# A change to a kernel

A Trainium2 kernel in Tile. Each change is traced through the code before it is run; then its result is given, and at the end why.

## The inputs

From the reference program:

~~~python
D_MODEL = 1024
BATCH = 1
SEQ = 256
DEPTH = 2
ATTN_HEADS = 8
ATTN_KV_HEADS = 2
ATTN_HEAD_DIM = D_MODEL // ATTN_HEADS
ATTN_WIDTH = ATTN_HEADS * ATTN_HEAD_DIM
ATTN_KV_WIDTH = ATTN_KV_HEADS * ATTN_HEAD_DIM
ATTN_ROT_DIM = ATTN_HEAD_DIM // 4
IDX_HEADS = 8
IDX_DIM = 64
IDX_ROT_DIM = IDX_DIM // 4
INDEX_TOPK = 256
Q_BLOCK = 128
ROPE_THETA = 500000.0
GDN_HEADS = 8
GDN_DK = 128
GDN_DV = 128
GDN_QK_WIDTH = GDN_HEADS * GDN_DK
GDN_WIDTH = GDN_HEADS * GDN_DV
GDN_QKV_WIDTH = 2 * GDN_QK_WIDTH + GDN_WIDTH
CONV_K = 4
CHUNK = 64
N_BRANCH = 2
NORM_EPS = 1e-6
IN_SPLITS = [
    ATTN_WIDTH,
    ATTN_KV_WIDTH,
    ATTN_KV_WIDTH,
    ATTN_WIDTH,
    IDX_HEADS * IDX_DIM,
    IDX_DIM,
    IDX_HEADS,
    GDN_QKV_WIDTH,
    GDN_WIDTH,
    GDN_HEADS,
    GDN_HEADS,
    N_BRANCH * D_MODEL,
]
IN_COLS = sum(IN_SPLITS)
IN_SPLIT_IDX = [sum(IN_SPLITS[:i + 1]) for i in range(len(IN_SPLITS) - 1)]
N_MIXERS = 4
HEADS_PER_GROUP = 4
NSA_HEADS = HEADS_PER_GROUP
def setup_inputs(seed=0):
    out = dict(first_inputs(seed))
    for name, value in second_inputs(seed + 1).items():
        if name != "x":
            out[name + "_2"] = value
    return out
def setup_inputs(seed=0):
    import zlib
    import numpy as np
    out = dict(_drawn_inputs(seed))
    spreads = {}
    factors = {'gdn_norm_gain': 2.714,
     'nsa_qk_gain_2': 4.113,
     'diff_qk_gain_2': 3.167,
     'gla_norm_2': 3.37,
     'hgrn_norm_2': 3.337,
     'ple_norm_2': 38.636,
     'diff_lambda_2': 4.219,
     'diff_norm_2': 5.619,
     'norm_ffn_2': 3.002}
    for name, (base, spread) in spreads.items():
        noise = np.random.default_rng([zlib.crc32(name.encode()), seed]).standard_normal(out[name].shape)
        drawn = base * np.exp(spread * noise) if base else spread * noise
        out[name] = __import__('jax').numpy.asarray(drawn.astype(out[name].dtype))
    for name, factor in factors.items():
        out[name] = (out[name] * factor).astype(out[name].dtype)
    return out
~~~

## The kernel

This version passes the check below. Parts that the changes do not touch are left out, as marked.

~~~python
import itertools
import math
from contextlib import ExitStack, contextmanager
import numpy as np
import concourse.bass as bass
import concourse.tile as tile
from concourse import mybir
F32 = mybir.dt.float32
F32R = mybir.dt.float32r
BF = mybir.dt.bfloat16
I32 = mybir.dt.int32
U32 = mybir.dt.uint32
# ... lines 13 to 15 left out
PSUM = bass.MemoryType.PSUM
T, D, P = 256, 1024, 128
KD = D // P
# ... lines 19 to 21 left out
def _consts():
# ... lines 23 to 30 left out
    groups = [
        [("ident", (k == m)), lv[8], lv[16], lv[32], lv[64], ("ntri", np.where(m <= k, 0.0, NEG))],
        [("freq", np.broadcast_to(np.concatenate([fa, fi])[None], (P, 24))), ("triu", (k <= m)), ("sl", (k > m)),
# ... lines 34 to 40 left out
    for g, parts in enumerate(groups):
        at = 0
# ... lines 43 to 45 left out
        out.append(np.concatenate([np.asarray(v).astype(np.float32) for _, v in parts], axis=1))
# ... lines 47 to 52 left out
def staggered(items, stages, lag=1):
    n = len(items)
    st = [None] * n
    for i in range(n + lag):
        if i < n:
            st[i] = stages[0](*items[i])
        if i >= lag:
            r = st[i - lag]
            for f in stages[1:]:
                r = f(r, *items[i - lag])
def interleave(*gens):
    gens = list(gens)
    while gens:
        for g in list(gens):
            if next(g, gens) is gens:
# ... lines 68 to 71 left out
def after(k, instructions):
    with ExitStack() as es:
        for i in instructions:
            es.enter_context(k.tc.issue_after(i.ins))
        yield
def raw_tile(k, shape, name="raw"):
    k.nraw += 1
    pool, tag = k.raws[k.nraw % len(k.raws)]
    return pool.tile(shape, F32, tag=tag, name=name)
def load_w(k, srcs, ncol, kb=KD, name="raw"):
    raw = raw_tile(k, [P, kb, ncol], name)
    c = 0
    for src in srcs if isinstance(srcs, (list, tuple)) else [srcs]:
        n = src.shape[1]
        with after(k, k.hold):
            k.last_load = k.nc.sync.dma_start(raw[:, :, c : c + n], src.rearrange("(k p) c -> p k c", p=P))
        c += n
    return raw
def split_tiles(k, shape, name):
    k.nspl += 1
    pool = k.spls[k.nspl % len(k.spls)]
    return pool.tile(shape, F32R, tag="wh", name=name + "hi"), pool.tile(shape, F32R, tag="wl", name=name + "lo")
def split(k, raw_view, shape, room=None):
    nc = k.nc
    if room:
        hi, lo = (room(shape) for _ in range(2))
# ... lines 98 to 108 left out
def loads(k, src, ncol, nk=KD, kload=4):
    for k0 in range(0, nk, kload):
        rows = slice(k0 * P, (k0 + kload) * P)
        yield load_w(k, [q[rows] for q in src] if isinstance(src, list) else src[rows], ncol, kload)
def chunks(k, src, ncol, nk=KD, kload=4, ksub=2, room=None, nroom=4, raws=None):
    for k0, raw in zip(range(0, nk, kload), raws or loads(k, src, ncol, nk, kload)):
        for k1 in range(0, kload, ksub):
            if room and (k0 + k1) // ksub < nroom:
                with after(k, k.last_T):
                    w = zip(*[split(k, raw[:, k1 + j, :], [P, ncol], room) for j in range(ksub)])
            else:
                w = [[t[:, j, :] for j in range(ksub)]
                     for t in split(k, raw[:, k1 : k1 + ksub, :], [P, ksub, ncol])]
            yield k0 + k1, list(w)
def ahead(k, src, ncol, n=2):
    g = chunks(k, src, ncol)
    return itertools.chain([next(g) for _ in range(n)], g)
def proj_tok(k, src, ncol, hl, evac, kload=4, ksub=2, pre=None, lag=1, room=None, nroom=4):
    nc = k.nc
    hi, lo = hl
    nk = hi.shape[1]
    ps = [k.pmm.tile([P, 512], F32, tag="mm", name=f"pt{tt}")[:, :ncol] for tt in range(2)]
    def go(tt, k0, w):
        sl = slice(tt * P, (tt + 1) * P)
        for j in range(ksub):
            kk = k0 + j
            k.last_mm = mm3(nc, ps[tt], hi[:, kk, sl], lo[:, kk, sl], w[0][j], w[1][j], kk == 0, kk == nk - 1)
    late = []
    for c in pre or chunks(k, src, ncol, nk, kload, ksub, room, nroom):
        go(0, *c)
        late.append(c)
        if len(late) > lag:
            go(1, *late.pop(0))
    evac(0, ps[0])
    for c in late:
        go(1, *c)
    evac(1, ps[1])
def mm_ch(nc, o, wh, wl, hi, lo, sl=slice(0, T)):
    for kk in range(KD):
        r = mm3(nc, o[:, sl], wh[:, kk, :], wl[:, kk, :], hi[:, kk, sl], lo[:, kk, sl], kk == 0, kk == KD - 1)
    return r
def proj_ch_steps(k, src, ncol, hl, evac, lw=256):
    nc = k.nc
    hi, lo = hl
    for l0 in range(0, ncol, lw):
        n = min(lw, ncol - l0)
        raw = load_w(k, src[:, l0 : l0 + n], n)
        ps = k.pmm.tile([P, 512], F32, tag="mm", name="pc")
        done = []
        for c0 in range(0, n, P):
            w = min(P, n - c0)
            wh, wl = split(k, raw[:, :, c0 : c0 + w], [P, KD, w])
# ... lines 161 to 165 left out
        yield
# ... lines 167 to 173 left out
def sumsq(k, ss, tt, j, x, junk):
    k.nc.scalar.activation(junk, x, AF.Square, scale=D**-0.5, accum_out=ss[:, tt, j : j + 1])
# ... lines 176 to 181 left out
def next_gain(k):
    if k.gains:
        k.gain = k.nrm.tile([P, D], F32, tag="gain", name="gain", bufs=1)
        k.nc.sync.dma_start(k.gain, k.gains.pop(0).partition_broadcast(P))
def tile_T(k, hl, src, tt, qs=(0, 1)):
    nc = k.nc
    hi, lo = hl
    sl = slice(tt * P, (tt + 1) * P)
    for q in qs:
        pool, tag, bufs = ((k.pmm, "mm", None), (k.pmx, "gd", 2))[tt]
# ... lines 192 to 195 left out
        h = hi[:, 4 * q : 4 * q + 4, sl]
        act = nc.scalar.copy(h, pt)
        dve = nc.vector.tensor_sub(lo[:, 4 * q : 4 * q + 4, sl], pt, h)
        k.last_T = k.last_T[-2:] + [act, dve]
def new_T(k):
    return [k.xt.tile([P, KD, T], F32R, tag="x" + n, name="x" + n) for n in "hl"]
def norm_T(k, xn=None, between=None, n=2):
    nc = k.nc
    hl = new_T(k)
    if xn is None:
        xn = k.wraw.tile([P, 2, D], F32, tag="raw", name="xn")
    for tt in range(2):
        r = rms(k, k.ss, tt)
        for h in halves(D):
            nc.vector.scalar_tensor_tensor(xn[:, tt, h], k.x[:, tt, h], r, k.gain[:, h], op0=ALU.mult, op1=ALU.mult)
        with ExitStack() as es:
            if between and tt:
                next(between)
                es.enter_context(k.tc.issue_after(k.last_mm.ins))
            tile_T(k, hl, xn[:, tt], tt)
    if between and n > 1:
        with k.tc.issue_after(k.last_mm.ins):
            interleave(between)
    next_gain(k)
    return hl
def gain_T(k, xn):
    nc = k.nc
    hl = new_T(k)
    for tt in range(2):
        for q, h in enumerate(halves(D)):
            nc.vector.tensor_tensor(xn[:, tt, h], k.x[:, tt, h], k.gain[:, h], op=ALU.mult)
            tile_T(k, hl, xn[:, tt], tt, (q,))
# ... lines 228 to 234 stand in the diff
def final_norm_T(k, ss1, ss3):
    nc = k.nc
    hl = new_T(k)
    xn = k.wraw.tile([P, 2, D], F32, tag="raw", name="xn")
    r1s = []
    for tt in range(2):
        r1 = rms(k, ss1, tt)
        q = k.nrm.tile([P, 1], F32, tag="fq", name="fq")
        nc.vector.tensor_mul(q, r1, r1)
        s3 = k.nrm.tile([P, 1], F32, tag="fs", name="fs")
        nc.vector.tensor_add(s3, ss3[:, tt, 0:1], ss3[:, tt, 1:2])
        nc.vector.scalar_tensor_tensor(s3, s3, q, k.eps, op0=ALU.mult, op1=ALU.add)
        r2 = k.nrm.tile([P, 1], F32, tag="nr", name="nr", bufs=4)
        k.last_pool = powm(k, r2, s3, -0.5)
        nc.vector.tensor_mul(r2, r2, r1)
        for h in halves(D):
            nc.vector.scalar_tensor_tensor(xn[:, tt, h], k.x[:, tt, h], r2, k.gain[:, h], op0=ALU.mult, op1=ALU.mult)
        tile_T(k, hl, xn[:, tt], tt)
        r1s.append(r1)
    with k.tc.issue_after(k.last_pool.ins):
        for tt in range(2):
# ... lines 256 to 267 left out
def setup(k, a):
# ... lines 269 to 271 left out
    k.x = cp.tile([P, 2, D], F32, name="x")
    for tt in range(2):
        for h in halves(D):
# ... lines 275 to 289 left out
    for tt in range(2):
        for j, h in enumerate(halves(D)):
            sumsq(k, k.ss, tt, j, k.x[:, tt, h], k.pmm.tile([P, 512], F32, tag="mm", name="junk"))
    k.pk = [packed(k, a, 0)]
def packed(k, a, l):
    nc = k.nc
    raw = k.nrm.tile([P, P], F32, tag="pkraw", name="pkraw", bufs=1)
    nc.sync.dma_start(raw[0:96], a["conv_w"][l].rearrange("k (b c) -> (k b) c", c=P))
    pt = k.pmm.tile([P, 512], F32, tag="mm", name="pkt")[:, :96]
    nc.tensor.transpose(pt, raw[:96], k.ident[:96, :96])
# ... lines 300 to 312 left out
def rope_setup(k, a):
    nc = k.nc
    cp = k.const
    with k.tc.tile_pool(name="rope", bufs=1) as sp:
# ... lines 317 to 321 left out
        for tt in range(2):
# ... lines 323 to 332 left out
        rest = 2 * math.pi
        sh = 8
        pieces = []
        for _ in range(3):
            c = math.floor(rest * 2.0**sh) / 2.0**sh
            pieces.append(c)
            rest -= c
            sh += 11
        pieces.append(rest)
# ... lines 342 to 368 left out
def block1_layer(k, a, l, hl, pre):
# ... lines 370 to 372 left out
    sm, big, un, one = k.b1pools
    if True:
        def bigt(name):
            return big.tile([P, 2048], F32, tag="big", name=name)
        def pst(name):
            return k.pmx.tile([P, 512], F32, tag="mx", bufs=3, name=name)
        def gdt(name):
            return k.pmx.tile([P, 512], F32, tag="gd", name=name)
# ... lines 381 to 390 left out
        proj_tok(k, None, 512, hl, ev_qi, pre=pre)
# ... lines 392 to 425 left out
        def conv(cb, ps):
# ... lines 427 to 432 left out
            th = sm.tile([P, T], F32, tag="w1", name="th", bufs=6)
            nc.scalar.activation(th, acc, AF.Tanh, scale=0.5)
            return acc, th
        def silu2(out, acc, th):
            nc.vector.scalar_tensor_tensor(out, th, 1.0, acc, op0=ALU.add, op1=ALU.mult)
        def ev_qk(kind, dst):
            def ev(cb, ps):
                h = cb
                acc, th = conv(cb + (8 if kind == "k" else 0), ps)
                silu2(dst[:, h, :], acc, th)
                sq = sm.tile([P, T], F32, tag="w1", name="sq", bufs=6)
                nc.gpsimd.tensor_tensor(sq, dst[:, h, :], dst[:, h, :], op=ALU.mult)
                for tt in range(2):
                    nc.tensor.matmul(rss[kind][:, tt, h : h + 1], sq[:, tt * P : (tt + 1) * P], k.ones,
                                     start=True, stop=True)
            return ev
        def conv_steps(c0, ev):
            return proj_ch_steps(k, w[:, c0 : c0 + 1024], 1024, hl, ev)
# ... lines 451 to 467 left out
        for tt in range(2):
# ... lines 469 to 498 left out
        nc.tensor.matmul(gp[:, 16:24], c["sl"], g[:, 0, :], start=True, stop=True)
# ... lines 500 to 519 left out
        def inverse(tt, U):
            sl = slice(tt * P, (tt + 1) * P)
# ... lines 522 to 533 left out
            yield
            for u in U:
                kkp = v4(gdt("kk"))
                u.at = un.tile(bc, F32, tag="at", name="at")
                for h, hh in enumerate(u.hs):
                    nc.tensor.matmul(kkp[:, h, :], kc[:, hh, sl], kc[:, hh, sl], start=True, stop=True)
# ... lines 540 to 549 left out
            yield
# ... lines 551 to 564 left out
            yield
# ... lines 566 to 571 left out
            for s in (8, 16):
                ev = lambda ap: ap.rearrange("p h (b two s) -> p h b two s", two=2, s=s)
                cv = lambda ap: ap.rearrange("p h (b s) -> p h b s", s=s)
                yield
                for u in U:
# ... lines 577 to 579 left out
                    nc.gpsimd.memset(ev(u.V)[:, :, :, 1, :], 0.0)
                yield
                for u in U:
# ... lines 583 to 586 left out
                    nc.scalar.copy(cv(u.X), ev(xp)[:, :, :, 0, :])
                yield
                for u in U:
# ... lines 590 to 592 left out
                    nc.scalar.copy(ev(u.V)[:, :, :, 0, :], cv(vp))
                yield
                for u in U:
# ... lines 596 to 599 left out
                    yo4 = ev(u.Y)[:, :, :, 1, :]
                    nc.vector.tensor_sub(yo4, yo4, cv(up))
            for s in (32, 64):
                prs = [(slice(b, b + s), slice(b + s, b + 2 * s)) for b in range(0, P, 2 * s)]
                yield
                for u in U:
                    xp = v4(gdt("xp"))
                    u.X = un.tile([P, 4, 64], F32, tag="X", name="X")
                    for ev_, _ in prs:
                        for h in range(4):
                            nc.tensor.matmul(xp[ev_, h, :s], u.Y[ev_, h, ev_], k.ident[ev_, ev_], start=True, stop=True)
                    for ev_, _ in prs:
                        nc.scalar.copy(u.X[ev_, :, :s], xp[ev_, :, :s])
                yield
                for u in U:
# ... lines 615 to 619 left out
                    for _, od_ in prs:
                        nc.scalar.copy(u.V[od_, :, :s], vp[od_, :, :s])
                yield
# ... lines 623 to 630 left out
            yield
        def outputs(tt, U):
            sl = slice(tt * P, (tt + 1) * P)
            col = lambda t_, hh: t_[:, tt * 8 + hh : tt * 8 + hh + 1]
            for u in U:
                kqp = v4(gdt("kq"))
                for h, hh in enumerate(u.hs):
                    nc.tensor.matmul(kqp[:, h, :], kc[:, hh, sl], qc[:, hh, sl], start=True, stop=True)
                nc.vector.tensor_tensor(u.d, u.d, kqp, op=ALU.mult)
            yield
            for u in U:
                if tt == 1:
                    ks = v4(gdt("ks"))
                    ng = un.tile(bc, F32, tag="C", name="ng")
                    for h, hh in enumerate(u.hs):
                        nc.tensor.matmul(ks[:, h, :], kc[:, hh, sl], St[:, hh, :], start=True, stop=True)
# ... lines 647 to 650 left out
            yield
# ... lines 652 to 658 left out
            yield
# ... lines 660 to 665 left out
            yield
# ... lines 667 to 672 left out
            yield
            for u in U:
                if tt == 1:
# ... lines 676 to 678 left out
                    for h, hh in enumerate(u.hs):
                        nc.tensor.matmul(qs[:, h, :], qc[:, hh, sl], St[:, hh, :], start=True, stop=True)
# ... lines 681 to 683 left out
            yield
        U = [units(), units()]
        interleave(inverse(0, U[0]))
        def ev_v(cb, ps):
            acc, th = conv(cb + 16, ps)
            silu2(th, acc, th)
            pt = pst("vtp")
            for tt in range(2):
                nc.tensor.transpose(pt[:, tt * P : (tt + 1) * P], th[:, tt * P : (tt + 1) * P], k.ident)
# ... lines 693 to 695 left out
        def ev_z(b, j):
            def ev(tt, ps):
                th = sm.tile([P, 512], F32, tag="w2", name="gth", bufs=2)
                nc.scalar.activation(th, ps, AF.Tanh, scale=0.5)
                o = G[b][:, tt, j * 512 : (j + 1) * 512]
                nc.vector.scalar_tensor_tensor(o, th, 1.0, ps, op0=ALU.add, op1=ALU.mult)
                if b == 0:
                    v = oaf[:, tt, j * 512 : (j + 1) * 512]
                    nc.gpsimd.tensor_tensor(v, v, o, op=ALU.mult)
            return ev
        def ev_g(b, j):
            def ev(tt, ps):
                th = sm.tile([P, 512], F32, tag="w2", name="gth", bufs=2)
                nc.scalar.activation(th, ps, AF.Tanh, scale=0.5)
                o = (oaf if b == 0 else k.x)[:, tt, j * 512 : (j + 1) * 512]
                nc.vector.scalar_tensor_tensor(o, th, 1.0, o, op0=ALU.add, op1=ALU.mult)
                if b == 1:
                    v = o.rearrange("p (h d) -> p h d", h=4)
                    nc.gpsimd.tensor_tensor(v, v, k.gng[l][:, None, :].to_broadcast([P, 4, P]), op=ALU.mult)
            return ev
        def gate(b, j):
            proj_tok(k, w[:, 7256 + b * 1024 + j * 512 : 7256 + b * 1024 + (j + 1) * 512], 512, hl, ev_g(b, j))
        def zed(b, j):
            c0 = (1536, 6216)[b] + j * 512
            proj_tok(k, w[:, c0 : c0 + 512], 512, hl, ev_z(b, j))
        G = [None, k.x]
        other = [(zed, 0), (zed, 1), (gate, 0), (gate, 1)]
        for i, _ in enumerate(itertools.chain(conv_steps(3144, ev_qk("q", qc)), conv_steps(5192, ev_v))):
# ... lines 724 to 740 left out
        for tt in range(2):
# ... lines 742 to 760 left out
            for _ in range(8):
# ... lines 762 to 773 left out
        def ev_qa(hg):
            def ev(tt, ps):
                qt = sm.tile([P, 512], F32, tag="w2", name="qa", bufs=2)
                nc.scalar.copy(qt, ps)
                rope(k, nc.gpsimd, sm, qt, 4, P, 16, tt, 0)
                pt = pst("qat")
                for m in range(4):
                    nc.tensor.transpose(pt[:, m * P : (m + 1) * P], qt[:, m * P : (m + 1) * P], k.ident)
                nc.scalar.copy(qaT[:, hg * 4 : hg * 4 + 4, tt * P : (tt + 1) * P],
                               pt.rearrange("p (m t) -> p m t", m=4))
            return ev
# ... lines 785 to 793 left out
        proj_tok(k, w[:, 1024:1536], 512, hl, ev_kv)
        for hg in range(2):
            proj_tok(k, w[:, hg * 512 : (hg + 1) * 512], 512, hl, ev_qa(hg))
        oa = bigt("oa").rearrange("p (t h d) -> p t h d", t=2, h=8)
        sc = P**-0.5
        def at_a(tt, hp):
# ... lines 800 to 806 left out
            mx = sm.tile([P, 2], F32, tag="mx", name="mx", bufs=3)
            nc.vector.tensor_reduce(mx, lp[:, :, :S], axis=AX.X, op=ALU.max)
            nc.vector.tensor_scalar(mx, mx, -sc, None, op0=ALU.mult)
            su = sm.tile([P, 2], F32, tag="su", name="su", bufs=3)
            pr = sm.tile([P, 2, T], F32, tag="p2", name="pr", bufs=3)
            for j in range(2):
                nc.scalar.activation(pr[:, j, :S], lp[:, j, :S], AF.Exp, scale=sc, bias=mx[:, j : j + 1],
# ... lines 814 to 845 left out
        if l == 1:
            fg = bigt("fg")[:, :D]
            nc.sync.dma_start(fg, a["final_gain"].partition_broadcast(P))
        k.after = k.last_split
        ml = [big.tile([P, KD, T], F32R, tag="big", name="m" + n) for n in "hl"]
        wo = a["w_out"][l]
        pre = ahead(k, wo[:, :512], 512)
        left = iter([(un, t) for t in ("d", "at", "C", "V", "Y", "ut", "d") for _ in range(2)] + [(sm, "w2")] * 2)
        def room(shape):
            pool, tag = next(left)
# ... lines 856 to 876 left out
        def ev_o(j):
            def ev(tt, ps):
                js = slice(j * 512, (j + 1) * 512)
                o = k.x[:, tt, js]
                if l == 0:
                    nc.vector.tensor_add(o, xr[:, tt, js], ps)
                    sumsq(k, ss1, tt, j, o, ps)
                else:
                    r = xr[:, tt, js]
                    nc.vector.tensor_add(r, r, ps)
                    sumsq(k, ss1, tt, j, r, ps)
                    nc.vector.tensor_mul(o, r, fg[:, js])
                    sumsq(k, k.ss, tt, j, o, ps)
            return ev
        proj_tok(k, None, 512, ml, ev_o(0), pre=pre)
        proj_tok(k, wo[:, 512:], 512, ml, ev_o(1), lag=4, room=room)
        if l == 0:
            pre = qi_ahead(k, a, 1)
            hl = norm_T(k)
            nc.gpsimd.dma_start(k.xd[1], k.x)
            return hl, pre
        pre = dqk_ahead(k, a, 0)
        return final_norm_T(k, ss1, k.ss), pre
def setup_b1(k, a, es):
    nc = k.nc
    xs = es.enter_context(k.tc.tile_pool(name="xdram", bufs=1, space=bass.MemoryType.DRAM))
    k.xd = [a["x"].rearrange("o (t p) d -> p (o t) d", p=P), xs.tile([P, 2, D], F32, name="xd")]
# ... lines 904 to 911 left out
def open_pools(k, es, raw_bufs=4, spl_bufs=3):
    tc = k.tc
    k.const = es.enter_context(tc.tile_pool(name="const", bufs=1))
    k.pmm = es.enter_context(tc.tile_pool(name="pmm", bufs=3, space=PSUM))
    k.pmx = es.enter_context(tc.tile_pool(name="pmx", bufs=2, space=PSUM))
    k.wraw = es.enter_context(tc.tile_pool(name="wraw", bufs=raw_bufs))
    k.wspl = es.enter_context(tc.tile_pool(name="wspl", bufs=spl_bufs))
    k.xt = es.enter_context(tc.tile_pool(name="xt", bufs=1))
    k.nrm = es.enter_context(tc.tile_pool(name="nrm", bufs=2))
    k.nsplit = 0
    k.spls = [k.wspl]
    k.nspl = -1
    k.nraw = 0
    k.last_T = []
    k.hold = []
    k.raws = [(k.wraw, "raw")]
# ... lines 928 to 943 left out
        r.on = cp.tile([P, 3, 64], F32, name=f"on{l}")
# ... lines 945 to 956 left out
def prepare_b2(k):
    nc = k.nc
    cp = k.const
    pt = k.pmm.tile([P, 512], F32, tag="mm", name="pct")[:, :70]
# ... lines 961 to 964 left out
    mx = cp.tile([P, 2], F32, name="lbm")
    ee = cp.tile([P, 4], F32, name="lbe")
    nc.vector.tensor_tensor(mx, lb[:, 0:2], lb[:, 2:4], op=ALU.max)
    for i in range(2):
        nc.vector.tensor_sub(ee[:, 2 * i : 2 * i + 2], lb[:, 2 * i : 2 * i + 2], mx)
    nc.scalar.activation(ee, ee, AF.Exp)
    nc.vector.tensor_add(mx, ee[:, 0:2], ee[:, 2:4])
    nc.vector.reciprocal(mx, mx)
    for i in range(2):
        nc.vector.tensor_mul(ee[:, 2 * i : 2 * i + 2], ee[:, 2 * i : 2 * i + 2], mx)
# ... lines 975 to 977 left out
    nc.vector.tensor_add(mx, ee[:, 0:2], ee[:, 2:4])
    nc.vector.tensor_sub(k.lb[:, 2:4], mx, ee[:, 0:2])
# ... lines 980 to 1000 left out
def block2_mixers(k, a, l, hl, pre):
# ... lines 1002 to 1006 left out
    with ExitStack() as es:
        sm = es.enter_context(tc.tile_pool(name=f"b2s{l}", bufs=2))
        one = es.enter_context(tc.tile_pool(name=f"b2o{l}", bufs=1))
        def pst(name):
            return k.pmx.tile([P, 512], F32, tag="mx", bufs=3, name=name)
        def gdt(name):
            return k.pmx.tile([P, 512], F32, tag="gd", name=name)
# ... lines 1014 to 1017 left out
        mix = one.tile([P, 2, D], F32, name="mix")
# ... lines 1019 to 1041 left out
        proj_tok(k, None, 512, hl, ev_dqk, pre=pre)
        if l == 0:
            with after(k, k.last_T):
# ... lines 1045 to 1054 left out
        proj_tok(k, w[:, 0:512], 512, hl, ev_n)
        proj_tok(k, [w[:, 512:652], w[:, 1164:1420]], 396, hl, ev_nd)
        nr = one.tile([P, 2, 6], F32, name="nr")
        for tt in range(2):
# ... lines 1059 to 1070 left out
        for tt in range(2):
# ... lines 1072 to 1084 left out
            sl = slice(tt * P, (tt + 1) * P)
            nc.scalar.copy(qT[:, :, sl], pt[:, :256].rearrange("p (m t) -> p m t", m=2))
            nc.scalar.copy(kTs[:, sl], pt[:, 256:384])
            nc.scalar.copy(kTw[:, sl], pt[:, 384:512])
# ... lines 1089 to 1092 left out
        def compressed():
# ... lines 1094 to 1105 left out
            BT = [n2("BT").rearrange("p (m n) -> p m n", m=16) for _ in range(2)]
# ... lines 1107 to 1119 left out
            yield
            for j in range(2):
                hp = gdt("hp")[:, :256]
                raws = [load_w(k, a["nsa_cmp_w1_2"][l, j, q * 1024 : (q + 1) * 1024, :], 256) for q in range(2)]
                for m in range(16):
                    nc.tensor.matmul(hp[32 * (m % 4) : 32 * (m % 4) + 32], BT[j][:, m], raws[m // 8][:, m % 8, :],
# ... lines 1126 to 1128 left out
                yield
# ... lines 1130 to 1132 left out
                th = n2("cth")[:, :32].rearrange("p (b n) -> p b n", b=2)
                nc.scalar.activation(th, ht, AF.Tanh, scale=0.5)
                nc.vector.scalar_tensor_tensor(th, th, 1.0, ht, op0=ALU.add, op1=ALU.mult)
                nc.vector.tensor_scalar(hid[:, j], th[:, :, :15], 0.5, None, op0=ALU.mult)
                yield
# ... lines 1138 to 1158 left out
            yield
# ... lines 1160 to 1164 left out
            yield
# ... lines 1166 to 1182 left out
            yield
# ... lines 1184 to 1196 left out
            yield
# ... lines 1198 to 1203 left out
        def softmax_map(lp, S, n, sc, name):
            mx = sm.tile([P, n], F32, tag="mx", name="mx", bufs=8)
            nc.vector.tensor_reduce(mx, lp, axis=AX.X, op=ALU.max)
            nc.vector.tensor_scalar(mx, mx, -sc, None, op0=ALU.mult)
            su = sm.tile([P, n], F32, tag="su", name="su", bufs=12)
            pr = n2(name).rearrange("p (n s) -> p n s", n=n)
            for j in range(n):
                nc.scalar.activation(pr[:, j, :S], lp[:, j, :], AF.Exp, scale=sc, bias=mx[:, j : j + 1],
# ... lines 1212 to 1221 left out
        def nsa_a(kind, tt, m):
            S = P * (tt + 1)
            sl = slice(tt * P, (tt + 1) * P)
            lps = [pst(f"nl{j}").rearrange("p (n s) -> p n s", n=2) for j in range(2)]
            for n, kT in enumerate((kTs, kTw)):
                for j in range(2):
                    rows = slice(64 * j, 64 * j + 64)
                    nc.tensor.matmul(lps[j][:, n, :S], qT[rows, m, sl], kT[rows, :S], start=True, stop=False)
# ... lines 1230 to 1253 left out
        def diff_a(kind, tt, par):
            S = P * (tt + 1)
            sl = slice(tt * P, (tt + 1) * P)
            lps = [pst(f"dl{cc}").rearrange("p (n s) -> p n s", n=2) for cc in range(2)]
            for n in range(2):
                for cc in range(2):
                    rows = slice(32 * (2 * par + cc), 32 * (2 * par + cc) + 32)
                    nc.tensor.matmul(lps[cc][:, n, :S], dT[rows, n, sl], dT[rows, 2 + n, :S], start=True, stop=False)
# ... lines 1262 to 1297 left out
        next(comp)
# ... lines 1299 to 1331 left out
        proj_tok(k, w[:, 1676:1948], 272, hl, ev_vr, kload=4, ksub=4)
        pt = k.pmm.tile([P, 512], F32, tag="mm", name="glt")
        for tt in range(2):
# ... lines 1335 to 1339 left out
        gp = k.pmm.tile([P, 512], F32, tag="mm", name="gp")[:, :T]
# ... lines 1341 to 1350 left out
        last, tc.cur_priority = tc.cur_priority, first
        for _ in comp:
            pass
        first, tc.cur_priority = tc.cur_priority, last
# ... lines 1355 to 1362 left out
        for tt in range(2):
            sl = slice(tt * P, (tt + 1) * P)
            nc.tensor.matmul(dgp[:, tt, 0:4], pgk[:, 0, sl], c["bd32"], start=True, stop=True)
            for cb in range(2):
                nc.tensor.matmul(dgp[:, tt, 4 + 2 * cb : 6 + 2 * cb], pgk[:, 1 + cb, sl], c["bd64"],
# ... lines 1368 to 1370 left out
        for tt in range(2):
# ... lines 1372 to 1383 left out
        for i, s in enumerate(LEVELS):
# ... lines 1385 to 1410 left out
            for tt in range(2):
                sl = slice(tt * P, (tt + 1) * P)
                hs = slice(tt * 64, (tt + 1) * 64)
                nc.tensor.matmul(pg[:, tt], Kt[:, 0, sl], Qg[:, :, hs], start=True, stop=True)
                for cb in range(2):
                    nc.tensor.matmul(ph[:, tt, 2 * cb : 2 * cb + 2], Kt[:, 1 + cb, sl], Qh[:, cb, :, hs],
# ... lines 1417 to 1430 left out
        last = lambda n: b4[:, :, n, 63:64].to_broadcast([P, 3, 64])
        nc.vector.tensor_tensor(E4[:, :, 1, :], last(1), b4[:, :, 1, :], op=ALU.subtract)
        nc.vector.tensor_tensor(E4[:, :, 0, :], last(0), b4[:, :, 0, :], op=ALU.subtract)
        nc.vector.tensor_tensor(E4[:, :, 0, :], E4[:, :, 0, :], last(1), op=ALU.add)
        nc.vector.tensor_copy(E4[:, :, 2, :], b4[:, :, 2, :])
        nc.vector.tensor_tensor(E4[:, :, 3, :], b4[:, :, 3, :], last(2), op=ALU.add)
# ... lines 1437 to 1449 left out
        last, tc.cur_priority = tc.cur_priority, first
# ... lines 1451 to 1455 left out
        tc.cur_priority = last
        def silu2(out, ps, n):
            th = w2("sth")[:, :n]
            nc.scalar.activation(th, ps, AF.Tanh, scale=0.5)
            nc.vector.scalar_tensor_tensor(out, th, 1.0, ps, op0=ALU.add, op1=ALU.mult)
# ... lines 1461 to 1463 left out
        proj_tok(k, w[:, 1948:2204], 256, hl, lambda tt, ps: silu2(og[:, tt, 0, :], ps, 256), kload=8, ksub=4)
        proj_tok(k, w[:, 2716:3228], 512, hl, ev_rio)
# ... lines 1466 to 1468 left out
        pre = ahead(k, wo[:, :512], 512)
        for tt in range(2):
# ... lines 1471 to 1490 left out
        def ev_o(j):
            def ev(tt, ps):
                o = k.x[:, tt, j * 512 : (j + 1) * 512]
                nc.vector.tensor_add(o, o, ps)
                sumsq(k, k.ss, tt, j, o, ps)
            return ev
        proj_tok(k, None, 512, ml, ev_o(0), pre=pre)
        raws = list(loads(k, wo[:, 512:], 512))
        setup = ple_setup(k, a, l)
        next(setup)
        left = iter([t[:, h] for t in (k.lvl.tile([P, n], F32R, tag=tag, name="left")
                                       for tag, n in (("AT", 2 * D), ("qbg", D), ("qbh", D)))
                     for h in halves(t.shape[1])])
        def room(shape):
            t = next(left, None)
            if t is None:
# ... lines 1507 to 1511 left out
        proj_tok(k, None, 512, ml, ev_o(1), lag=4, pre=chunks(k, None, 512, room=room, raws=raws))
# ... lines 1513 to 1516 left out
def ple_setup(k, a, l):
    nc = k.nc
    pr = raw_tile(k, [P, 2, 256], "ple_p")
    nc.sync.dma_start(pr, a["p_2"][l, 0].rearrange("(t p) d -> p t d", p=P))
    raw = load_w(k, a["ple_w_proj_2"][l], D, 2)
    k.ple_load = k.last_load
    ph = k.wspl.tile([P, 2, T], F32R, tag="wh", name="ple_h")
    pl = k.wspl.tile([P, 2, T], F32R, tag="wl", name="ple_l")
    pt = k.pmm.tile([P, 512], F32, tag="mm", name="plet").rearrange("p (a b) -> p a b", a=2)
    for j in range(2):
        for tt in range(2):
            nc.tensor.transpose(pt[:, j, tt * P : (tt + 1) * P], pr[:, tt, j * P : (j + 1) * P], k.ident)
    nc.scalar.copy(ph, pt)
    nc.vector.tensor_sub(pl, pt, ph)
    gp, k.gp_every = k.gp_every, 1
    ws = [[[t[:, i, :] for i in range(2)] for t in split(k, raw[:, :, h], [P, 2, 512])] for h in halves(D)]
    k.gp_every = gp
    def ev(h):
        return lambda tt, ps: nc.scalar.activation(k.pp[:, tt, h], ps, AF.Copy, scale=0.5)
    for h, w in zip(halves(D), ws):
        yield
# ... lines 1538 to 1549 stand in the diff
        def f(tt, ps):
            th = sm.tile([P, 512], F32, tag="h", name="pth")
            nc.scalar.activation(th, ps, AF.Tanh, scale=rs[tt])
# ... lines 1553 to 1567 stand in the diff
        k.pp = one.tile([P, 2, D], F32, name="ple_pp")
        wg, wu, wd = a["ffn_w_gate_2"][0], a["ffn_w_up_2"][0], a["ffn_w_down_2"][0]
        def room(shape):
            return sm.tile(shape, F32R, tag="room", name="wr", bufs=16)
        def down(tt, fb, hh, hl_, ds):
            ts = slice(tt * P, (tt + 1) * P)
            for j in range(2):
                k.last_mm = mm3(nc, acc[tt][j], hh[:, ts], hl_[:, ts], *ds[j], fb == 0, fb == F // P - 1)
        NF = F // P
        prev = []
        for f0 in range(0, F, 256):
            rg = load_w(k, wg[:, f0 : f0 + 256], 256)
            ru = load_w(k, wu[:, f0 : f0 + 256], 256)
            if f0 == 0:
                pre = [split(k, r[:, :, :P], [P, KD, P]) for r in (rg, ru)]
                hi, lo = norm_T(k, between=setup)
                acc = [[k.pmx.tile([P, 512], F32, tag=("mx", "gd")[tt], bufs=(3, 2)[tt], name=f"fa{tt}{j}")
                        for j in range(2)] for tt in range(2)]
            rd = load_w(k, wd[f0 : f0 + 256, :], D, 2)
            for b in range(2):
                cs = slice(b * P, (b + 1) * P)
                gu = k.pmm.tile([P, 512], F32, tag="mm", name="gu")
                for i, r in enumerate((rg, ru)):
                    ws = split(k, r[:, :, cs], [P, KD, P]) if f0 or b else pre[i]
                    mm_ch(nc, gu[:, i * T : (i + 1) * T], *ws, hi, lo)
                th = sm.tile([P, T], F32, tag="fth", name="fth", bufs=3)
                nc.scalar.activation(th, gu[:, :T], AF.Tanh, scale=0.5)
                nc.vector.scalar_tensor_tensor(th, th, 1.0, gu[:, :T], op0=ALU.add, op1=ALU.mult)
                nc.vector.scalar_tensor_tensor(th, th, 0.5, gu[:, T:], op0=ALU.mult, op1=ALU.mult)
                hh = sm.tile([P, T], F32R, tag="fh", name="hh", bufs=3)
                hl_ = sm.tile([P, T], F32R, tag="fl", name="hl", bufs=3)
                nc.scalar.copy(hh, th)
                nc.gpsimd.tensor_sub(hl_, th, hh)
                fb = f0 // P + b
                prev.append((fb, hh, hl_, rd[:, b, :]))
                if 0 < fb < NF - 2 or fb == NF - 1:
                    pb, ph, pl, dw = prev.pop(0)
                    dh, dl = split(k, dw, [P, D])
                    for tt in range(2):
                        down(tt, pb, ph, pl, [(dh[:, h], dl[:, h]) for h in halves(D)])
        new_ss(k)
        last = [(fb, hh, hl_, [split(k, dw[:, h], [P, 512], room) for h in halves(D)]) for fb, hh, hl_, dw in prev]
        for tt in range(2):
            with tc.issue_after(k.last_mm.ins):
                for q in last:
# ... lines 1613 to 1617 left out
        ple(k, a, l, sm, ple_ahead(k, a, l), room)
        pre = dqk_ahead(k, a, 1)
        return norm_T(k), pre
def moe(k, a, l, setup):
    nc, tc = k.nc, k.tc
    c = k.c
    with (
        tc.tile_pool(name="mo", bufs=2) as sm,
        tc.tile_pool(name="mo1", bufs=1) as tok,
        tc.tile_pool(name="mo2", bufs=1) as one,
        tc.tile_pool(name="wraw2", bufs=5) as k.wraw2,
        tc.tile_pool(name="wspl2", bufs=2) as wspl2,
    ):
        k.const = one
        ch = tok.tile([P, 2, D], F32R, tag="xh", name="ch")
        cl = tok.tile([P, 2, D], F32R, tag="xl", name="cl")
        load_consts(k, a, "cst3")
        k.pp = one.tile([P, 2, D], F32, name="ple_pp")
        xn = k.wraw.tile([P, 2, D], F32, tag="raw", name="xn")
        rw = k.nrm.tile([P, KD, 12], F32, tag="pk0", name="rw", bufs=1)[:, :, :8]
        nc.scalar.dma_start(rw, a["moe_router_2"][0].rearrange("(k p) c -> p k c", p=P))
        rs = k.nrm.tile([P, 2, KD, 8], F32R, tag="pkraw", name="rs", bufs=1)
        rh, rl = rs[:, 0], rs[:, 1]
        nc.scalar.copy(rh, rw)
        nc.vector.tensor_sub(rl, rw, rh)
        hi, lo = norm_T(k, xn, setup, 1)
        mxt = lambda name: k.pmx.tile([P, 512], F32, tag="mx", bufs=3, name=name)
        with after(k, k.last_T):
            for tt in range(2):
                nc.scalar.copy(ch[:, tt], xn[:, tt])
                (nc.vector if tt else nc.gpsimd).tensor_sub(cl[:, tt], xn[:, tt], ch[:, tt])
# ... lines 1649 to 1656 left out
        for tt in range(2):
# ... lines 1658 to 1661 left out
        i8 = one.tile([P, 2, 8], U32, name="i8")
        i8f = one.tile([P, 2, 8], F32, name="i8f")
        s1 = one.tile([P, 2, 8], F32, name="sel1")
        s2 = one.tile([P, 2, 8], F32, name="sel2")
        sel = one.tile([P, 2, 8], F32, name="sel")
        for tt in range(2):
            nc.vector.max(m8[:, tt], lg[:, tt])
            nc.vector.max_index(i8[:, tt], m8[:, tt], lg[:, tt])
            nc.vector.tensor_copy(i8f[:, tt], i8[:, tt])
            nc.vector.tensor_scalar(s1[:, tt], io8, i8f[:, tt, 0:1], None, op0=ALU.is_equal)
            nc.vector.tensor_scalar(s2[:, tt], io8, i8f[:, tt, 1:2], None, op0=ALU.is_equal)
            nc.vector.tensor_add(sel[:, tt], s1[:, tt], s2[:, tt])
        pp_ = mxt("pos")[:, :16]
        nc.tensor.matmul(pp_, c["su"], sel.rearrange("p t e -> p (t e)"), start=True, stop=False)
        nc.tensor.matmul(pp_[:, 8:16], onesm, sel[:, 0], start=False, stop=True)
        pos = one.tile([P, 2, 8], F32, name="pos")
        nc.vector.tensor_copy(pos, pp_.rearrange("p (t e) -> p t e", t=2))
        k.raws = [(k.wraw2, "raw")] * 5 + [(k.wraw, "raw")] * 4 + [(k.xt, "xh"), (k.xt, "xl")]
# ... lines 1680 to 1686 stand in the diff
        nc.scalar.activation(wt[:, :, 1], wt[:, :, 1], AF.Exp)
        nc.vector.tensor_scalar(wt[:, :, 0], wt[:, :, 1], 1.0, None, op0=ALU.add)
        nc.vector.reciprocal(wt[:, :, 0], wt[:, :, 0])
        nc.vector.tensor_mul(wt[:, :, 1], wt[:, :, 1], wt[:, :, 0])
        for tt in range(2):
            nc.vector.tensor_scalar(cmb[:, tt], s1[:, tt], wt[:, tt, 0:1], None, op0=ALU.mult)
            nc.vector.scalar_tensor_tensor(cmb[:, tt], s2[:, tt], wt[:, tt, 1:2], cmb[:, tt],
                                           op0=ALU.mult, op1=ALU.add)
        wg, wu, wd = a["moe_w_gate_2"][0], a["moe_w_up_2"][0], a["moe_w_down_2"][0]
        def gather(e, base):
            oh = sm.tile([P, 2, 2, P], F32R, tag="oh", name="oh", bufs=1)
            io = c["iota"][:, base : base + P]
            at = lambda v, tt, i: v[:, tt, e + i : e + i + 1]
            for i in range(2):
                for tt in range(2):
                    k.last_dve = nc.vector.tensor_scalar(oh[:, tt, i], io, at(pos, tt, i), at(sel, tt, i),
                                                         op0=ALU.is_equal, op1=ALU.mult)
            xg = [sm.tile([P, KD, 2, P], F32R, tag=f"xg{i}", name=f"xg{i}", bufs=1) for i in range(2)]
            for i, src in enumerate((ch, cl)):
                for q in range(4):
                    ps = k.pmx.tile([P, 512], F32, tag="mx", bufs=3, name="gat").rearrange("p (b s) -> p b s", b=2)
# ... lines 1708 to 1715 left out
            for i in range(2):
                ow = sm.tile([P, 2, P], F32, tag="ow", name="ow", bufs=1)
                pt = k.pmx.tile([P, 512], F32, tag="mx", bufs=3, name="owt")[:, :T]
# ... lines 1719 to 1728 left out
        def gate_up(e, f0, xg, done):
            gu = []
            for nm, wm in (("g", wg), ("u", wu)):
                ps = k.pmm.tile([P, 512], F32, tag="mm", name="m" + nm)
                for k0 in range(0, KD, 4):
                    raw = load_w(k, wm[e, k0 * P : (k0 + 4) * P, f0 : f0 + 512], 512, 4)
                    for k1 in range(0, 4, 2):
                        with after(k, router):
                            wh, wl = split(k, raw[:, k1 : k1 + 2], [P, 2, 512])
# ... lines 1738 to 1748 left out
        def transp(h):
            pt = k.pmx.tile([P, 512], F32, tag="mx", bufs=3, name="hT").rearrange("p (b s) -> p b s", b=4)
# ... lines 1751 to 1753 left out
            hl_ = sm.tile([P, 4, P], F32R, tag="hl", name="hl")
# ... lines 1755 to 1757 left out
        def down(e, f0, h2, st):
            if f0 == 0:
                st.acc = [k.pmx.tile([P, 512], F32, tag="gd", name=f"ya{j}") for j in range(2)]
            for b0 in range(0, 4, 2):
                raw = load_w(k, wd[e, f0 + b0 * P : f0 + (b0 + 2) * P, :], D, 2)
                for b in range(2):
                    dh, dl = split(k, raw[:, b], [P, D])
                    ft = (f0 // P) + b0 + b
                    for j in range(2):
                        js = slice(j * 512, (j + 1) * 512)
                        mm3(nc, st.acc[j], h2[0][:, b0 + b], h2[1][:, b0 + b], dh[:, js], dl[:, js],
                            ft == 0, ft == F // P - 1)
            if f0 + 512 < F:
                return
            ws, st.ohT = st.back
            st.y = yh, yl = split_tiles(k, [P, D], "y")
            for j in range(2):
                js = slice(j * 512, (j + 1) * 512)
                nc.scalar.activation(yh[:, js], st.acc[j], AF.Copy, scale=ws)
                nc.vector.scalar_tensor_tensor(yl[:, js], st.acc[j], ws, yh[:, js], op0=ALU.mult, op1=ALU.subtract)
        def scatter(e, st):
# ... lines 1779 to 1790 stand in the diff
            nxt = gather(0, base)
            if base == 0:
                router.append(k.last_dve)
            prev = done = None
            for e, f0 in steps:
                if f0 == 0:
                    st = K()
                    st.xg, st.back = nxt[e % 2]
                h = gate_up(e, f0, st.xg, done)
                done = None
                router.clear()
                if f0 == 1024:
                    k.hold = []
                if f0 == F - 512 and e % 2 and e < 7:
                    nxt = gather(e + 1, base)
                if base == 0 and (e, f0) == (0, 1024):
                    counts()
                if prev:
                    down(*prev)
                    if f0 == 0:
                        done = e - 1, prev[3]
                prev = (e, f0, transp(h), st)
            down(*prev)
            scatter(e, st)
        def counts():
            ptot = mxt("ptot")[:1, :8]
            for tt in range(2):
                nc.tensor.matmul(ptot, k.ones, sel[:, tt], start=tt == 0, stop=tt == 1)
            cnt = one.tile([1, 1], F32, name="cnt")
            cnti = one.tile([1, 1], I32, name="cnti")
            nc.vector.tensor_reduce(cnt, ptot, axis=AX.X, op=ALU.max)
            nc.vector.tensor_copy(cnti, cnt)
            k.ntok = nc.values_load(cnti[0:1, 0:1], min_val=0, max_val=T)
        new_ss(k)
# ... lines 1825 to 1843 stand in the diff
        'gla_norm_2', 'hgrn_lb_logits_2', 'hgrn_norm_2', 'norm_ffn_2', 'ffn_w_gate_2', 'ffn_w_up_2', 'ffn_w_down_2',
        'moe_router_2', 'moe_w_gate_2', 'moe_w_up_2', 'moe_w_down_2', 'ple_norm_2', 'ple_w_gate_2', 'ple_w_proj_2']
def program(tc, a, out):
    with ExitStack() as es:
        k = K()
        k.nc, k.tc = tc.nc, tc
        open_pools(k, es)
        a = dict(a, out=out)
        setup(k, a)
        cp = k.const
        with k.tc.tile_pool(name="const1", bufs=1) as k.const:
            load_consts(k, a, "cst1")
            rope_setup(k, a)
            pre = qi_ahead(k, a, 0)
            hl = norm_T(k)
            setup_b1(k, a, es)
            with ExitStack() as e1:
                k.b1pools = [e1.enter_context(tc.tile_pool(name="b1" + n, bufs=b))
                             for n, b in (("s", 2), ("b", 6), ("u", 2), ("o", 1))]
                for l in range(2):
                    hl, pre = block1_layer(k, a, l, hl, pre)
        k.const = cp
        with ExitStack() as e2:
            setup_b2(k, a, e2)
            hl, pre = ffn_dense(k, a, 0, block2_mixers(k, a, 0, hl, pre))
            ple1 = block2_mixers(k, a, 1, hl, pre)
        k.const = cp
        moe(k, a, 1, ple1)
def kernel(**inputs):
# ... lines 1873 to 1876 left out
    for name in _INS + list(CONSTS):
# ... lines 1878 to 1880 left out
    out = nc.dram_tensor("out", (1, T, D), F32, kind="ExternalOutput").ap()
# ... lines 1882 to 1885 left out
~~~

## The check

Each version is built for the chip and then run in the instruction-level simulator with its race detector on. The run must end, and the outputs must be finite and agree with the reference within bounds. A version can fail by a data race, a semaphore race, a deadlock, NaN or inf, wrong values, a read of memory that it has not written, or a refusal by the build. The simulator fills memory that was never written with NaN and refuses most reads of bytes that still belong to an earlier tile. Tile gives a tile its slot at its first write; tiles of one tag take their slots in the order in which the code first writes them, while other ready work may be reordered; a deadlock over slots is found when the kernel is built. The race detector takes semaphore waits and drains, with what follows from them, as order. Queue order serves between TensorE's matmuls and transposes, except in the row-tile case below; on another engine it does not order a compute instruction's write after an earlier compute instruction's read, whatever the distance. It also counts as data races, when nothing orders them, two engines on one PSUM bank and 32-partition quadrant, reads included; two matmuls from different row tiles of one tiling mode into one bank and quadrant; and two Pool instructions in which different Q7 cores both read or both write the same 16 partitions, the cores being counted from each operand's start partition. A wait on an engine's compute instruction covers its earlier compute instructions. Most reads of SBUF or PSUM bytes last written under another tensor's name are refused, padding included.

## Change 1, to the kernel above

~~~diff
--- before.py
+++ after.py
@@ -228,7 +228,7 @@
     rs = []
     for tt in range(2):
         r = rms(k, k.ss, tt)
-        nc.vector.tensor_scalar(r, r, 0.5, None, op0=ALU.mult)
+        nc.gpsimd.tensor_scalar(r, r, 0.5, 0.0, op0=ALU.mult, op1=ALU.add)
         rs.append(r)
     next_gain(k)
     return hl, rs
@@ -1538,12 +1538,10 @@
         proj_tok(k, None, 512, (ph, pl), ev(h), pre=[(0, w)])
 def ple_ahead(k, a, l):
     return ahead(k, a["ple_w_gate_2"][l][:, :512], 512)
-def ple(k, a, l, sm, pre, room=None, raws=None, xn=None):
+def ple(k, a, l, sm, pre, room=None, last=False):
     nc = k.nc
     wg = a["ple_w_gate_2"][l]
-    if xn is None:
-        xn = k.wraw.tile([P, 2, D], F32, tag="raw", name="xn")
-    hl, rs = gain_T(k, xn)
+    hl, rs = gain_T(k, k.wraw.tile([P, 2, D], F32, tag="raw", name="xn"))
     if l == 0:
         new_ss(k)
     def ev(j):
@@ -1553,15 +1551,25 @@
             sl = slice(j * 512, (j + 1) * 512)
             nc.vector.scalar_tensor_tensor(th, th, 1.0, k.pp[:, tt, sl], op0=ALU.add, op1=ALU.mult)
             o = k.x[:, tt, sl]
-            nc.vector.tensor_add(o, o, th)
-            if l == 0:
+            if last:
+                nc.vector.tensor_add(th, o, th)
+                nc.sync.dma_start(a["out"][0, tt * P : (tt + 1) * P, sl], th)
+            else:
+                nc.vector.tensor_add(o, o, th)
                 sumsq(k, k.ss, tt, j, o, ps)
-            else:
-                nc.sync.dma_start(a["out"][0, tt * P : (tt + 1) * P, sl], o)
         return f
-    proj_tok(k, None, 512, hl, ev(0), pre=pre)
-    proj_tok(k, wg[:, 512:], 512, hl, ev(1), lag=1 if room is None else 4, room=room,
-             pre=raws and chunks(k, None, 512, raws=raws))
+    def later(g):
+        while True:
+            with after(k, k.last_T if last else []):
+                c = next(g, None)
+            if c is None:
+                return
+            yield c
+    proj_tok(k, None, 512, hl, ev(0), pre=later(pre))
+    if room is None:
+        proj_tok(k, None, 512, hl, ev(1), pre=later(chunks(k, wg[:, 512:], 512)))
+    else:
+        proj_tok(k, wg[:, 512:], 512, hl, ev(1), lag=4, room=room)
 def ffn_dense(k, a, l, setup):
     nc, tc = k.nc, k.tc
     with tc.tile_pool(name="ff", bufs=2) as sm, tc.tile_pool(name="ff1", bufs=1) as one:
@@ -1680,7 +1688,7 @@
         k.nraw = -1
         k.spls = [k.wspl] * 3 + [wspl2] * 2
         k.nspl = -1
-        k.xt = tok
+        xt = k.xt
         wt = one.tile([P, 2, 2], F32, name="wt")
         cmb = one.tile([P, 2, 8], F32, name="cmb")
         nc.vector.tensor_tensor(wt[:, :, 1], m8[:, :, 1], m8[:, :, 0], op=ALU.subtract)
@@ -1779,12 +1787,16 @@
             for tt in range(2):
                 for j in range(2):
                     js = slice(j * 512, (j + 1) * 512)
-                    ps = k.pmx.tile([P, 512], F32, tag="mx", bufs=3, name="sc")
+                    if e == 7 and tt and j:
+                        ps = k.pmm.tile([P, 512], F32, tag="mm", name="sc")
+                    else:
+                        ps = k.pmx.tile([P, 512], F32, tag="mx", bufs=3, name="sc")
                     for i, y in enumerate(st.y):
                         nc.tensor.matmul(ps, st.ohT[:, tt * P : (tt + 1) * P], y[:, js], start=i == 0, stop=i == 1)
                     o = k.x[:, tt, js]
-                    nc.vector.tensor_add(o, o, ps)
+                    add = nc.vector.tensor_add(o, o, ps)
                     if e == 7:
+                        k.last_x = [add]
                         sumsq(k, k.ss, tt, j, o, ps)
         def experts(base):
             steps = [(e, f0) for e in range(8) for f0 in range(0, F, 512)]
@@ -1825,19 +1837,18 @@
         router = []
         k.hold = [k.ple_load]
         experts(0)
-        k.raws = [(k.wraw, "raw")]
-        k.spls = [wspl2]
-        raws = list(loads(k, a["ple_w_gate_2"][l][:, :512], 512))
-        raws2 = list(loads(k, a["ple_w_gate_2"][l][:, 512:], 512))
-        pre = chunks(k, None, 512, raws=raws)
-        pre = itertools.chain([next(pre) for _ in range(2)], pre)
-        k.raws = [(k.wraw2, "raw")] * 5
-        k.spls = [k.wspl]
+        def rest():
+            k.raws = raws[:9]
+            with after(k, k.last_x):
+                pre = ple_ahead(k, a, l)
+            k.xt = xt
+            ple(k, a, l, sm, pre, last=True)
+            k.raws = raws
+        raws = k.raws
+        rest()
         with tc.If(k.ntok > P):
             experts(P)
-        k.spls = [k.wspl] * 3 + [wspl2] * 2
-        k.nspl = -1
-        ple(k, a, l, sm, pre, raws=raws2, xn=k.wraw2.tile([P, 2, D], F32, tag="raw", name="xn"))
+            rest()
 _INS = ['x', 'positions', 'norm_gain', 'w_in', 'conv_w', 'a_log', 'dt_bias', 'gdn_norm_gain', 'idx_k_gain', 'w_out',
         'final_gain', 'p_2', 'norm_attn_2', 'w_in_2', 'w_out_2', 'nsa_cmp_pos_2', 'nsa_cmp_w1_2', 'nsa_cmp_w2_2',
         'nsa_qk_gain_2', 'diff_qk_gain_2', 'diff_lambda_2', 'diff_norm_2', 'gla_w_gate2_2', 'gla_b_gate_2',
~~~

### Trace

1. The diff, in order.
 - `gain_T`: the halving of `r` ([P,1], tag "nr") moves from VectorE to GpSimd and gains `op1=add 0.0`.
 - `ple`: `xn` always comes from `k.wraw` tag "raw". `last` replaces `raws`/`xn`. The final sum goes into `th` (tag "h") and is stored from there, so `k.x` is no longer updated. `later` wraps the chunk generators with edges to `k.last_T`.
 - `moe`: `k.xt = tok` becomes `xt = k.xt`.
 - `scatter`: for e=7, tt=1, j=1 the bank comes from `pmm` "mm" instead of `pmx` "mx". `k.last_x` is recorded.
 - Tail: `rest()` runs once before the `If`, and again inside it after `experts(P)`.

2. Operands of the moved halving. `r` is used as `scale=rs[tt]`, a per-partition pointer. If it lies in SBUF, GpSimd can reach it. In and out start at partition 0 and have equal extent, so each Q7 core rereads and rewrites its own 16 partitions. That also rules out a clash of different Q7 cores with a preceding Pool instruction on `r`: core k reads what core k wrote. The value is r*0.5+0, unchanged. The body of `rms` is left out, but `r` is one tile and its accesses are tracked by Tile. The ACT Tanh gets a semaphore on the Pool write rather than the DVE write.

3. `ple` for l=0: `ple(k, a, l, sm, ple_ahead(k, a, l), room)`. `last` is False, so `else` updates `o` and takes `sumsq`, as the old l==0 branch did. `later(pre)` enters `after(k, [])`, which is empty, and passes the chunks through. `room` is given, so the second half is the old call with lag 4. Nothing changes besides step 2.

4. `ple` for l=1, slots. `ple_ahead` takes one raw [P,4,512] (8 KiB) and two splits. `xn` [P,2,1024] is 8 KiB in `wraw`, which has four slots; the raw slots it may wait for belong to expert weights whose splits come earlier in the code. Then come one more raw for `ev(0)` and two for `ev(1)`, drawn from `raws[:9]` (five `wraw2`, four `wraw`). Does the cut to nine matter? It removes `(k.xt,"xh")` and `(k.xt,"xl")`, the tags `new_T` now takes with `k.xt` being the original pool at one buffer. `hl` first waits for the last expert raw in those slots, whose splits precede it. No later raw of `ple` asks for the slot while `hl` lives, so no cycle forms.

5. Why not `tok` any more? `ch` and `cl` hold `tok` "xh"/"xl", and `gather` in `experts(P)` reads them after the first `rest()`. The new `k.xt` leaves them alone. The size [P,8,256] is 8 KiB, the same as the tile `norm_T` already put there, so space does not grow.

6. Split edges. `later` puts splits 3 and 4 of `ev(0)` and all four of `ev(1)` behind `k.last_T`. `proj_tok` calls it after `gain_T`; four `tile_T` calls leave four entries from this very pass. Those copies depend on `xn` and PSUM slots only, never on the later splits. Edges run forward in the code. In the second pass, the entries and `k.last_x` were renewed by `gain_T` and `scatter` inside the `If`, so no edge points out of the block from these. `router` is cleared and `k.hold` emptied at f0=1024 of the first pass.

7. PSUM. `pmm` 3 + "mx" 3 + "gd" 2 make eight banks, unchanged. The last `sc` takes an "mm" slot after mg and mu, both written earlier; its readers are the add and the `sumsq` that overwrites it. `tile_T` tt=0 uses "mm" and tt=1 uses "gd", whose `ya0`/`ya1` end at `yh`/`yl` in `down(*prev)`, before `scatter`. `proj_tok` then needs two "mm" slots of three, and the second tile of its `ev(1)` pair follows the release of one of the first pair. The matmul pair has `start=i == 0`, so stale written-bits are cleared.

8. The store from `th`. `nc.vector.tensor_add(th, o, th)` is an in-place elementwise operation, both SBUF inputs starting at partition 0. The sync DMA reads `th`; the slot is not handed on until that DMA has completed. All [P,512] bytes were written by the Tanh.

9. Does `out` race with itself, being stored in both passes? It is a plain DRAM tensor. Tag "h" has two slots if its other users match: a store frees its slot before a later `th` is written there. In the second pass `th`' 0 waits on the release of the slot's last tile, which itself waited on store 0; likewise for the other regions, in the same order. So each second store follows the first store's completion through the slot waits, even without tracking on `out`. Where the branch is not taken, only the first stores exist.

10. Values on the second pass. `last` leaves `k.x` as x plus experts(0), so `experts(P)` adds onto an uncorrupted sum. `k.ss` is rewritten by `sumsq` at e=7 in that pass; `new_ss` is skipped because l is 1. `k.pp` is only read. `k.gain` stays if `k.gains` is empty after `norm_T`; the list is left out, but the ple gain is the last norm the program uses. A token past slot 128 gives a wrong first output, overwritten by the second store. With the branch untaken, the first output is complete, since no expert holds more than P tokens.

11. `k.x` across the `If`: `experts(P)` writes it after the first `rest()` reads it in `gain_T` and `ev`; these are tile accesses, ordered by Tile. Python names close: `raws` is assigned before `rest()` is called, `xt` is a closure, `k.last_x` is set at e=7.

12. Weighing. The riskiest new access is the double store to `out`, closed by the reuse of tag "h"; next is the reuse of the `k.xt` slots, closed by `raws[:9]`. What remains uncertain is the unseen bodies of `rms` and `split`, and the builder's handling of `ple` inside the block. The forecast is that the version passes.

Verdict before the run: it passes the check (chance of passing: 82 in 100).

### Result

The version passed the check. It also gave the right result on a Trainium2 chip.

## Why change 1 passed

A near version deadlocked:

~~~text
DeadlockException: Deadlock detected!
Tile xh_22737 (needed by I-22745, InstTensorCopy from kernel.py::197) is waiting for a slot of tag 'xh' (without tag= or offset=, a tile's tag is its name) of pool 'mo1' (bufs=1); all of that tag's slots are held by ch_13818.
If the tiles on a line above must be live at the same time, raise bufs= for their tag or give some of them another tag.
  line 1892, in kernel: with tile.TileContext(nc, schedule_with_timeline_sim=True) as tc:
~~~

From that version to this one:

~~~diff
--- before.py
+++ after.py
@@ -1539,5 +1539,5 @@
 def ple_ahead(k, a, l):
     return ahead(k, a["ple_w_gate_2"][l][:, :512], 512)
-def ple(k, a, l, sm, pre, room=None, ot=None):
+def ple(k, a, l, sm, pre, room=None, last=False):
     nc = k.nc
     wg = a["ple_w_gate_2"][l]
@@ -1552,14 +1552,14 @@
             nc.vector.scalar_tensor_tensor(th, th, 1.0, k.pp[:, tt, sl], op0=ALU.add, op1=ALU.mult)
             o = k.x[:, tt, sl]
-            if ot is None:
+            if last:
+                nc.vector.tensor_add(th, o, th)
+                nc.sync.dma_start(a["out"][0, tt * P : (tt + 1) * P, sl], th)
+            else:
                 nc.vector.tensor_add(o, o, th)
                 sumsq(k, k.ss, tt, j, o, ps)
-            else:
-                nc.vector.tensor_add(ot[:, tt, sl], o, th)
-                nc.sync.dma_start(a["out"][0, tt * P : (tt + 1) * P, sl], ot[:, tt, sl])
         return f
     def later(g):
         while True:
-            with after(k, k.last_T if ot is not None else []):
+            with after(k, k.last_T if last else []):
                 c = next(g, None)
             if c is None:
@@ -1689,5 +1689,5 @@
         k.spls = [k.wspl] * 3 + [wspl2] * 2
         k.nspl = -1
-        k.xt = tok
+        xt = k.xt
         wt = one.tile([P, 2, 2], F32, name="wt")
         cmb = one.tile([P, 2, 8], F32, name="cmb")
@@ -1838,15 +1838,16 @@
         k.hold = [k.ple_load]
         experts(0)
-        def rest(ot):
+        def rest():
+            k.raws = raws[:9]
             with after(k, k.last_x):
                 pre = ple_ahead(k, a, l)
-            ple(k, a, l, sm, pre, ot=ot)
-        ot = k.wraw2.tile([P, 2, D], F32, tag="raw", name="ot")
-        k.raws = k.raws[5:]
-        k.nraw = -1
-        rest(ot)
+            k.xt = xt
+            ple(k, a, l, sm, pre, last=True)
+            k.raws = raws
+        raws = k.raws
+        rest()
         with tc.If(k.ntok > P):
             experts(P)
-            rest(ot)
+            rest()
 _INS = ['x', 'positions', 'norm_gain', 'w_in', 'conv_w', 'a_log', 'dt_bias', 'gdn_norm_gain', 'idx_k_gain', 'w_out',
         'final_gain', 'p_2', 'norm_attn_2', 'w_in_2', 'w_out_2', 'nsa_cmp_pos_2', 'nsa_cmp_w1_2', 'nsa_cmp_w2_2',
~~~

The place where this could most easily have broken is the home of `hl`. `gain_T` calls `new_T`, which takes tags "xh" and "xl" from `k.xt`, and `ple` now runs before `experts(P)`. There `gather` still reads `ch` and `cl`, the tiles under those tags in `tok`, a pool with one buffer.

The near version kept `k.xt = tok`. Its message says a new `xh` in pool 'mo1' waits while `ch_13818` holds the only slot. The instruction is the copy into `hi` in `tile_T`, `act = nc.scalar.copy(h, pt)`; likely the one in the first `rest`, since the message does not name the call. `ch` is released only after the later `gather`, which is inside the `If`; that block, scheduled as a unit, also writes `k.x` and so must follow the first `rest`'s reads of `k.x`, which wait for that copy, so the build finds a cycle. The rule is Tile's, shown by the message: when all of a tag's slots are held, its next tile waits until an earlier one's accesses are done.

The passing version leaves `k.xt` as the outer pool: `xt = k.xt`, then `k.xt = xt`. Its earlier users are `new_T`'s tiles and expert raws, whose readers come earlier in the code. `k.raws = raws[:9]` drops the two entries on those tags, so no load inside `ple` competes with the live `hl`.

The old kernel could use `tok` because the only `ple` call in `moe` came after `experts(P)`.

The trace in hindsight. Step 5 decided it: it saw that `gather` in `experts(P)` still reads `ch` and `cl`, and step 4 added the cut to nine entries. Step 12 put the double store to `out` ahead of this; the near run shows the slot of `hl` was a real danger. Two details are wrong, neither of which changes the verdict. Step 7 counts `sumsq` among the readers of the last `sc`, but it reads `o` and only writes its junk output into `ps`. Step 6 says that the copies depend on `xn` and PSUM slots only, but they also wait for the `hl` slots, as step 4 says.

Step 9 rested on "if its other users match", since part of `gate_up` is left out; the pass does not show which wait orders the two stores, nor that both ran, since it is not stated whether the simulated run took the `If`. Steps 2, 10 and 12 leaned on the unseen `rms`, `split` and `k.gains`; the pass settles `rms` and `split` for this run, but `k.gains` matters only to the second pass, which may not have run. The chip run gave the right result too, though whether it took the `If` is not stated.

To carry over. When work moves ahead of a later reader, check each tile it allocates against the slots that reader still keeps live: here `hl` in a one-buffer pool whose tags `ch` and `cl` hold at least until the last `gather`.
